# A change to a kernel

A Trainium2 kernel in raw Bass. Each change is traced through the code before it is run; then its result is given, and at the end why.

## The inputs

From the reference program:

~~~python
D_MODEL = 1024
BATCH = 1
SEQ = 512
DEPTH = 1
N_META = 16
BLOCK = 128
LEAD = BLOCK
FOX_HD = 64
FOX_HEADS = D_MODEL // FOX_HD
FOX_W = FOX_HEADS * FOX_HD
RET_HEADS = 4
RET_DK = D_MODEL // (2 * RET_HEADS)
RET_DV = 2 * RET_DK
RET_QK = RET_HEADS * RET_DK
RET_V = RET_HEADS * RET_DV
D_FF = ((8 * D_MODEL // 3 + 127) // 128) * 128
IN_SIZES = (FOX_W, FOX_W, FOX_W, FOX_HEADS, RET_QK, RET_QK, RET_V, RET_V, D_MODEL, D_MODEL)
N_IN = sum(IN_SIZES)
IN_SPLITS = [int(s) for s in np.cumsum(IN_SIZES)[:-1]]
EPS = 1e-6
GN_EPS = 1e-5
ROPE_BASE = 10000.0
FORGET_BIAS_INIT = 3.0
NEG = -1e30
_first_inputs = first_inputs
_narrow_inputs = first_inputs
DEPTH_2 = 2
GRID_W = 64
CTX_LEN = 256
HEAD_DIM = 64
NA_HEADS = 6
NA_WIN_R = 8
NA_WIN_C = 16
SG_GROUPS = 4
SG_CHUNK = 128
GQA_Q_HEADS = 6
GQA_KV_HEADS = 2
Q_BLOCK = 128
ROPE_THETA = 10000.0
D_A = NA_HEADS * HEAD_DIM
D_B = SG_GROUPS * HEAD_DIM
D_C = GQA_Q_HEADS * HEAD_DIM
D_MIX = D_A + D_B + D_C
N_MOD = 6
def setup_inputs(seed=0):
    out = dict(first_inputs(seed))
    for name, value in second_inputs(seed + 1).items():
        if name != "x":
            out[name + "_2"] = value
    return out
def setup_inputs(seed=0):
    import zlib
    import numpy as np
    out = dict(_drawn_inputs(seed))
    spreads = {}
    factors = {'b_mod_2': 4.01,
     'rpb_2': 34.637,
     'b_s_2': 35.327,
     'g_sgu_2': 39.426,
     'g_q_2': 8.0,
     'g_k_2': 8.0,
     'g_out_2': 8.0}
    for name, (base, spread) in spreads.items():
        noise = np.random.default_rng([zlib.crc32(name.encode()), seed]).standard_normal(out[name].shape)
        drawn = base * np.exp(spread * noise) if base else spread * noise
        out[name] = jnp.asarray(drawn.astype(out[name].dtype))
    for name, factor in factors.items():
        out[name] = (out[name] * factor).astype(out[name].dtype)
    return out
~~~

## The kernel

This version passes the check below. Parts that the changes do not touch are left out, as marked.

~~~python
import concourse.bass as bass
from concourse import mybir
import numpy as np
F32 = mybir.dt.float32
F32R = mybir.dt.float32r
BF16 = mybir.dt.bfloat16
U16 = mybir.dt.uint16
ACT = mybir.ActivationFunctionType
ALU = mybir.AluOpType
AX = mybir.AxisListType.X
D = 1024
KT = 8
# ... lines 13 to 22 left out
NW, AHEAD = 4, 1
# ... lines 24 to 33 left out
HEADS = [6, 7, 8, 9, 10, 11, 0, 1, 2, 3, 4, 5]
class Signal:
    def __init__(self, sem, step=1):
        self.sem, self.step, self.n, self.at, self.known = sem, step, 0, {}, False
    def did(self, *keys):
        self.n += self.step
        for k in keys:
            self.at[k] = self.n
        return self.sem, self.step
    def here(self, key):
        self.at[key] = self.n
    def of(self, key):
        return self.sem, self.at[key] if self.known else 0
    def so_far(self):
        return self.sem, self.n
class Counted:
    def then_inc(self, sem, step):
        return self
# ... lines 52 to 56 left out
    def activation(self, *a, **k):
        return Counted()
    def tensor_tensor(self, *a, **k):
        return Counted()
# ... lines 61 to 78 left out
    def dma_start(self, *a, **k):
        return Counted()
    def wait_ge(self, *a, **k):
        return None
    def preload_act_table_set(self, *a):
        return None
# ... lines 85 to 91 stand in the diff
        self.act = Signal(nc.alloc_semaphore("scalar_results"))
        self.dve = Signal(nc.alloc_semaphore("vector_results"))
        self.pool = Signal(nc.alloc_semaphore("pool_results"))
        self.w_in = [Signal(nc.alloc_semaphore(f"weight_in{i}"), 16) for i in range(NW)]
# ... lines 96 to 101 stand in the diff
        self.buffers()
# ... lines 103 to 109 stand in the diff
        return self.loads[key]
    def at(self, name, shape, dt, offset):
        assert offset % 32 == 0, (name, offset)
        size = 2 if dt in (BF16, U16) else 4
# ... lines 114 to 118 left out
    def buffers(self):
# ... lines 120 to 151 left out
        self.weight_slots("values", 2, p)
# ... lines 153 to 223 left out
        self.KSA, p = at("KSA", [128, 2, 768], F32R, p)
        self.KLA, p = at("KLA", [128, 2, 768], F32R, p)
# ... lines 226 to 230 left out
    def weight_slots(self, name, n, p):
        h, p = self.at(f"W{name}h", [128, n, 1024], F32R, p)
        l, p = self.at(f"W{name}l", [128, n, 1024], F32R, p)
        for i in range(n):
            self.slots.append((name, h[:, i, :], l[:, i, :]))
        return p
    def slot_numbers(self, name):
        return [i for i, s in enumerate(self.slots) if s[0] == name]
# ... lines 239 to 243 left out
    def w(self, i, cols):
        name, h, l = self.slots[self.slot[i]]
        return h[:, 0:cols], l[:, 0:cols]
    def w_arrived(self, i):
        return self.w_in[i % NW].sem, 16 * (i // NW + 1)
# ... lines 249 to 252 left out
    def bank(self, key):
        return self.bank_of[key]
    def fence(self, name):
        return [(s, ("bar", name)) for s in (self.mm, self.act, self.dve, self.pool)]
    def plans(self):
# ... lines 258 to 267 left out
        def loaded(i, k):
            return [(self.x_in[2 * i + k // 4], "x"), (self.const_in, "all")]
# ... lines 270 to 297 left out
    def head_keys(self, h):
        r = key_rows(h)
        return self.KA[r:r + 64, h // 2, :] if h < 6 else self.KC[r:r + 64, 0, :]
# ... lines 301 to 329 left out
class Norm:
    def __init__(self, p, id, chunks, scale, bias, dst, off, XC, SQ, PA, ready, needs):
        self.id, self.chunks, self.scale, self.bias, self.dst, self.off = id, chunks, scale, bias, dst, off
        self.XC, self.SQ, self.PA, self.ready, self.needs, self.p = XC, SQ, PA, ready, needs, p
# ... lines 334 to 349 left out
    def xc4(self, i, g):
        return self.h4(i, g) if self.dst is None else self.part(self.XC, i, 4 * g, self.off)
# ... lines 352 to 362 left out
    def out(self, i, k):
        return [(self.p.pool if k >= 4 else self.p.dve, ("low", self.id, i, k // 4))]
    def of_chunk(self, c0):
        return [i for i, c in enumerate(self.chunks) if c[0] == c0][0]
# ... lines 367 to 418 left out
def stacked_fox(p, h):
    return [(p.act, ("sk_twice", h)), (p.pool, ("sq_low", h)), (p.pool, ("sk_low", h)), (p.dve, ("sk_low", h))]
# ... lines 421 to 449 left out
def ffn_items(f, lag, gate, others=()):
    tiles = []
    for ci, (j0, nj) in enumerate(CH):
# ... lines 453 to 457 left out
    for i, x in enumerate(items):
        out.append(x)
        while n < len(others) and n * (len(items) - 24) < (i - 12) * len(others):
            out.append((others[n], 0, None))
# ... lines 462 to 465 left out
def chain(norms, i):
    out = []
    for N in norms:
        if not N.rms:
            out += [(("mean", N, i), 1.0, 0.9), (("centre", N, i), 0.5, 4.0)]
        out += [(("square", N, i), 1.0, 0.9), (("root", N, i), 0.5, 8.5 if N.dst is None else 7.5 if N.rms else 9.0)]
    return out
def woven(items, chains):
    t, pos, out = 0.0, 0, []
    at = [x[2] if x[1] is None else None for x in chains]
    todo = [list(x[0]) for x in chains]
    while pos < len(items) or any(todo):
        due = [j for j in range(len(chains)) if todo[j] and at[j] is not None and at[j] <= t]
        if due:
            j = min(due, key=lambda j: at[j])
            s, took, later = todo[j].pop(0)
            out.append(s)
            if s[0] == "root":
                out.append(("apply", *s[1:]))
# ... lines 485 to 488 left out
        if pos < len(items) and (gate is None or (not todo[gate] and at[gate] is not None and at[gate] <= t)):
            out.append(items[pos][0])
            t += items[pos][1]
            for j, x in enumerate(chains):
# ... lines 493 to 496 left out
        t = min(at[j] for j in range(len(chains)) if at[j] is not None and at[j] > t)
    return out
def last_of(items, kind, c, n):
    return max(i for i, x in enumerate(items) if x[0][0] == kind and x[0][-1] == c and (n is None or x[0][1] is n))
def first_sequence(p):
# ... lines 502 to 504 left out
    items += [(("close", "top"), 0, None), (("open", "values", [(p.mm, ("fo", "f1", 2, 7, 1))]), 0, None)]
    items += [(("rk", s, 0), 2.8, 2) for s in range(4)]
    items.append((("bar", "mix"), 0, 3))
    for s in range(4):
        items.append((("rk", s, 1), 2.8, 3))
        if s >= 2:
            items.append((("radd", s - 2), 0, None))
        if s >= 1:
            items.append((("rturn", s - 1), 0.9, None))
    items.append((("close", "values"), 0, None))
# ... lines 515 to 521 left out
def projection_items(l, gate):
    items = []
    heads = head_items(l)
    for n, (s, c) in enumerate(heads):
        if c == 2 and heads[n - 1][1] == 1:
            items.append((("bar", f"x{l}"), 0, gate(2)))
        first = all(x[0] != s for x in heads[:n])
        last = all(x[0] != s for x in heads[n + 1:])
        items.append((("qk", l, s, first, last, c), 2.8, gate(c)))
    return items + [(("tick", l, 1), 0.5, None), (("tick", l, 2), 0.5, None), (("close", "latent"), 0, None)]
def second_sequence(p):
# ... lines 533 to 537 left out
    items.append((("vectors", 1), 0, None))
# ... lines 539 to 546 left out
def latent_sequence(p, l):
# ... lines 548 to 556 left out
    items.append((("close", "top"), 0, None))
    if l == 0:
        a = p.norms["a1"]
        items.append((("open", "latent", [(p.mm, ("fo", "g0", 2, 7, 2))]), 0, None))
# ... lines 561 to 564 left out
    return woven(items, chains)
def by_columns(x):
    return x.rearrange("p (c r) -> p r c", r=8)
def by_rows(x):
# ... lines 569 to 574 stand in the diff
    def __init__(self, n, h, i, half, blocks, ready, out, add=(), bias=None, keys=()):
        self.n, self.h, self.i, self.half, self.blocks, self.ready, self.keys = n, h, i, half, blocks, ready, keys
        self.out, self.add, self.bias, self.hooks, self.head_done = out, add, bias, [], False
class FoxUnits:
    def __init__(self, p):
        self.p, self.id, self.l, self.units, self.joined, self.lag, self.slots = p, "fox", None, [], True, 2, 4
        late = fox_steps(False)
        for h in range(16):
            sel, v = p.SEL[:, h, :].bitcast(BF16), h // 2 * 128
            for i in range(4):
# ... lines 585 to 597 left out
                d.hooks = [("fox", *x[1:]) for x in late if x[0] == 4 * h + i]
                self.units.append(d)
# ... lines 600 to 629 left out
class LatentUnits:
    def __init__(self, p, l):
        self.p, self.id, self.l, self.PT, self.units, self.joined, self.lag = p, f"l{l}", l, p.PTA, [], False, 2
        self.slots = 3
        self.last, self.out_by = {}, {}
# ... lines 635 to 642 stand in the diff
                    V, half, col = p.VA[:, :, h // 2 * 128:h // 2 * 128 + 128], h % 2, h * 64
                    context = [V[:, 3, :], V[:, 4, :]]
                else:
# ... lines 646 to 662 left out
                head.append(Unit(m, h, i, half, blocks, ready, out, (), bias, keys))
                if h in (5, 11):
                    self.out_by[i, 0 if h == 5 else 2] = len(self.units) + i
            self.units += head
            self.last[h] = len(self.units) - 1
            if h < 5:
                head[0].hooks.append(("bias_load", h + 1))
                head[3].hooks.append(("bias_add", h + 1))
# ... lines 671 to 677 stand in the diff
                    if j < 2 * nz:
                        head[i].hooks.append(("squares", j // 2, 1 + j % 2))
            if h == 11:
                head[3].hooks.append(("bias_add", 0))
            if h == 5:
                head[0].hooks.append(("root", 6, 18))
                for i in (1, 2, 3):
                    for j in range(nz)[2 * i - 2:2 * i]:
                        head[i].hooks += [("scale", j, 1), ("scale", j, 2)]
        self.units[nz].hooks.append(("gate_guess",))
        self.units[nz + 1].hooks.append(("gate_root",))
        for i in range(nz):
            self.units[i].hooks.append(("gate_stats", i))
            self.units[nz + 1 + i].hooks.append(("gate_scale", i))
            self.units[nz + 3 + i].hooks.append(("gating", i))
            self.units[nz + 3 + i].hooks.append(("gated", i))
    def qk(self, d, a, z):
        p, s, ks, c = self.p, d.h % 2, key_slot(d.h), d.i * 128
        return p.QSA[:, s, c:c + 128], p.KSA[:, ks, a:z], p.KLA[:, ks, a:z]
    def exps(self, u, a, z):
        return self.p.PbA[:, u % 3, a:z]
class Engine:
    def __init__(self, p):
        self.p = p
    def begin(self, e):
        self.e, self.used, self.next, self.fin, self.tile, self.partial = e, 0, 0, set(), {}, []
    def get(self, name, idx, cols, raw=False):
        i = self.used
        self.used += 1
        if len(self.p.order) == i:
            self.p.order.append((name, idx, cols, raw))
        assert self.p.order[i] == (name, idx, cols, raw)
# ... lines 710 to 714 left out
    def ahead(self):
        order, before = self.p.order, self.p.before
        while self.next < len(order) and self.next <= self.used + AHEAD:
            i = self.next
            if not order[i][3]:
                if before[i] is not None and before[i] not in self.fin:
# ... lines 721 to 727 left out
    def partial_sum(self, N, kind, i):
        n = len(self.partial)
        self.partial.append((kind, N.id, i))
# ... lines 731 to 734 left out
class TensorE(Engine):
    def begin(self, e):
# ... lines 737 to 739 left out
        self.parts, self.turn = {}, {}
    def take(self, key, *freed, n=1, part=None):
        if self.divided:
            of = self.parts[part]
# ... lines 744 to 753 left out
            self.free[i] = []
        self.free[b] = list(freed)
        if n == 2:
# ... lines 757 to 765 stand in the diff
    def mm3(self, o, wh, wl, xh, xl, first, last):
        self.e.matmul(o, wh, xh, start=first, stop=False)
        self.e.matmul(o, wh, xl, start=False, stop=False)
        return self.e.matmul(o, wl, xh, start=False, stop=last)
    def get(self, name, idx, cols, raw=False):
        i = super().get(name, idx, cols, raw)
        if not raw:
            n, self.empty = self.empty[0], self.empty[1:]
            self.p.slot[i], self.p.before[i] = n, self.held.get(n)
            self.p.opened[i] = self.events.pop(n, [])
# ... lines 776 to 779 left out
    def finished(self, i):
        self.fin.add(i)
        if not self.p.order[i][3] and self.p.slot[i] not in self.closed:
            self.empty = self.empty + [self.p.slot[i]]
# ... lines 784 to 792 left out
    def lin(self, name, idx, kt, X, off, chunks, key, freed, ready=None, first=0):
# ... lines 794 to 798 left out
        for c, (c0, n) in enumerate(chunks):
            b = self.take((*key, c), freed(c))
            for k in ks:
                for s, x in ready(c0, n, k) if ready else ():
# ... lines 803 to 808 left out
    def lin_tok(self, name, g, X, tiles, key, freed, ready=None):
# ... lines 810 to 812 left out
        for i, c0 in enumerate(tiles):
            b = self.take((*key, i), freed(i))
            for k in range(8):
                if i == 0 and k % 4 == 0:
                    e.wait_ge(*p.lo.of(u[k // 4]))
                for s, x in ready(c0, 128, k) if ready else ():
# ... lines 819 to 828 left out
    def tile_item(self, name, idx, kt, X, off, at, key, freed, first, last, ready=None, start=0):
# ... lines 830 to 838 left out
        for j in range(kt):
            k = (start + j) % kt
            for s, x in ready(k) if ready else ():
# ... lines 842 to 911 left out
    def mean(self, N, i):
        p, e = self.p, self.e
        b = self.take(("mean", N.id, i), (p.act, ("mean", N.id, i)))
        for g in (0, 1):
            for k in range(4 * g, 4 * g + 4):
                for s, x in N.ready(i, k):
# ... lines 918 to 920 left out
    def total(self, N, kind, i, *freed):
        p, e = self.p, self.e
        x, before = self.partial_sum(N, kind, i)
# ... lines 924 to 940 left out
    def ret_turn(self, s):
        p = self.p
        nm, m, chs = ret_item(s)
        for c, (c0, n) in enumerate(chs):
            self.rope(p.PRM, p.rot(s, c), n, ("r", s, c), [(p.act, ("rot", s, c))])
    def rope(self, perm, src, n, key, ready):
        p, e = self.p, self.e
        b = self.take(("rope", *key), (p.dve, ("sin", *key)))
        for s, x in ready:
            e.wait_ge(*s.of(x))
        e.matmul(p.psb(b, n), perm, src, start=True, stop=True).then_inc(*p.mm.did(("rope", *key)))
    def features(self, src, tiles, cols, key, freed, ready=None):
        p, e = self.p, self.e
        for f in cols:
            b = self.take((*key, f), freed(f))
            for s, x in ready(f) if ready else ():
                e.wait_ge(*s.of(x))
            for j, i in enumerate(tiles):
# ... lines 959 to 1005 left out
    def fox(self):
# ... lines 1007 to 1017 left out
        self.divide([0, 1, 0, 1], [3, 7])
# ... lines 1019 to 1057 left out
    def attention(self, A):
        n = len(A.units)
        for u in range(n + A.lag + 1):
# ... lines 1061 to 1066 left out
            if not A.joined and u > A.lag:
                self.values(A, u - A.lag - 1)
    def scores(self, A, u):
        p, e = self.p, self.e
        d = A.units[u]
        for hook in d.hooks:
            self.hook(A, *hook)
        b = self.take(("a", A.id, u), (p.act, ("exp", A.id, u)), n=2 if d.n > 512 else 1,
                      part="a" if A.joined or d.h >= 6 else "a1")
        for s, x in d.ready:
            e.wait_ge(*s.of(x))
        for a, z, k in d.keys:
            extra = [x for x in d.add if a <= x[2] < z]
            q, high, low = A.qk(d, k, k + z - a)
            e.matmul(p.psb2(b, a, z), q, high, start=True, stop=False)
            t = e.matmul(p.psb2(b, a, z), q, low, start=False, stop=not extra)
            for x in extra:
                t = e.matmul(p.psb2(b, x[2], x[3]), x[0], x[1], start=False, stop=x is extra[-1])
        t.then_inc(*p.mm.did(("a", A.id, u)))
    def turned(self, A, u):
        p, e = self.p, self.e
        d = A.units[u]
        if A.joined:
            b = self.take(("b", A.id, u), (p.act, ("pt", A.id, u)), n=2, part="b")
            e.wait_ge(*p.dve.of(("scaled", A.id, u)))
            for j, c in enumerate(d.blocks):
                e.transpose(p.psb2(b, j * 128, j * 128 + 128), A.exps(u, c, c + 128), p.IDF)
            t = e.transpose(p.psb2(b, 512, 640, NMETA), A.exps(u, 0, NMETA), p.IDF)
        else:
            one = len(d.blocks) <= 4
            b = self.take(("b", A.id, u), (p.act, ("pt", A.id, u)), n=1 if one else 2, part="b1" if one else "b")
            e.wait_ge(*p.act.of(("exp", A.id, u)))
            for j, (c, r, v) in enumerate(d.blocks):
                t = e.transpose(p.psb2(b, j * 128, j * 128 + 128), A.exps(u, c, c + 128), p.IDF)
        t.then_inc(*p.mm.did(("b", A.id, u)))
    def values(self, A, u):
        p, e = self.p, self.e
        d = A.units[u]
        b = self.take(("c", A.id, u), (p.dve, ("o", A.id, u)), part="c")
        e.wait_ge(*p.act.of(("pt", A.id, u)))
        n = len(d.blocks)
        for j, (c, r, v) in enumerate(d.blocks):
            t = e.matmul(p.psb(b, 128), A.PT[0:r, u % 2, j * 128:j * 128 + 128], v, start=j == 0, stop=j == n - 1)
        t.then_inc(*p.mm.did(("c", A.id, u)))
    def head_values(self, A, u):
# ... lines 1112 to 1116 left out
        for n, (r, w, x, a, z) in enumerate(steps):
            t = e.matmul(p.PS[r:r + 64, b, a:z], w, x, start=n < 2, stop=n >= len(steps) - 2)
        t.then_inc(*p.mm.did(("c", A.id, h)))
    def mix(self):
        p, e = self.p, self.e
        for br, (wg, wo, Y) in enumerate((("w_ga", "w_of", p.YAs), ("w_gb", "w_or", p.YBs))):
# ... lines 1123 to 1168 left out
    def value_turn(self, l, m):
# ... lines 1170 to 1173 left out
        for j, (a, z) in enumerate(VALUE_TILES if m < 3 else PLAIN_TILES):
# ... lines 1175 to 1179 left out
            if f == "mean":
                self.head_mean(l, t, c)
            elif f == "turn":
                self.rope(p.PAX, p.qk_out(l, t, c), 512, ("x", l, t), [(p.dve, ("hs", l, t, c))])
# ... lines 1184 to 1192 stand in the diff
    def output(self, l):
        p = self.p
        for ci in (1, 0) if l == 0 else (0,):
            tiles = range(4) if ci == 0 else (4, 5)
            self.features(p.OT, tiles, (3, 4, 5, 6, 7, 0, 1, 2), ("of", l, ci), lambda f: (p.dve, ("of", l, ci, f)),
                          lambda f: [(p.scaled_by(f)[0], ("scaled", l, tiles[-1], p.scaled_by(f)[1]))])
# ... lines 1199 to 1211 left out
class ScalarE(Engine):
# ... lines 1213 to 1215 left out
    def split(self, i):
        p, e = self.p, self.e
        cols = p.order[i][2]
        e.wait_ge(*p.w_arrived(i))
        if p.before[i] is not None:
            e.wait_ge(*p.mm.of(("w", p.before[i])))
        for s, x in p.opened[i]:
            e.wait_ge(*s.of(x))
        e.activation(p.w(i, cols)[0], p.Wf[:, i % NW, 0:cols], ACT.Copy).then_inc(*p.hi.did(i))
# ... lines 1225 to 1239 left out
    def step(self, what, *a):
# ... lines 1241 to 1293 left out
        elif what == "qk":
# ... lines 1295 to 1301 left out
            e.activation(p.qk_third(l, s, c), src, ACT.Copy,
                         scale=mul if g is None else 1.0).then_inc(
# ... lines 1304 to 1307 left out
    def evacuate(self, N, kind, key, i):
        p, e = self.p, self.e
        x, before = self.partial_sum(N, kind, i)
        e.wait_ge(*p.mm.of((key, N.id, i)))
        if before:
            e.wait_ge(*p.mm.of(before))
        e.activation(N.PA[:, x, 0:N.n(i)], p.psb(p.bank((key, N.id, i)), N.n(i)), ACT.Copy, scale=32.0).then_inc(
            *p.act.did((key, N.id, i)))
    def squares(self, N, i):
        p, e = self.p, self.e
        for g in (0, 1):
            if N.rms:
                for k in range(4 * g, 4 * g + 4):
                    for s, x in N.ready(i, k):
# ... lines 1322 to 1343 left out
    def apply(self, N, i):
# ... lines 1345 to 1348 left out
        for g in (0, 1):
            if N.rms:
                e.wait_ge(*p.dve.of(("xn", N.id, i, 4 * g + 3)))
            else:
# ... lines 1353 to 1356 left out
                if N.dst is None:
                    continue
                e.wait_ge(*p.act.of(("end", N.id, i, 4 * g + 3)))
            e.activation(N.to4(i, g, 0), N.xc4(i, g), ACT.Copy).then_inc(*p.act.did(("high", N.id, i, g)))
# ... lines 1361 to 1368 left out
    def hidden_high(self, f, j, c):
# ... lines 1370 to 1375 left out
        e.activation(f.hidden(j - j0, c)[0], f.tm(c), ACT.Copy).then_inc(*p.act.did(("hid_high", f.tag, j, c)))
    def rotated(self, s, c):
# ... lines 1378 to 1380 left out
        e.activation(p.rot(s, c), p.psb(p.bank(("rot", s, c)), n), ACT.Copy).then_inc(*p.act.did(("rot", s, c)))
    def retention(self):
# ... lines 1383 to 1393 left out
        for u in range(17):
# ... lines 1395 to 1403 left out
            if u >= 1:
# ... lines 1405 to 1407 left out
                e.activation(p.YT[:, i, h * 256:h * 256 + 256], p.psb(p.bank(("ro", u - 1)), 256), ACT.Copy).then_inc(
# ... lines 1409 to 1413 left out
    def values_out(self, dst, key, n, base, meta=False):
        p, e = self.p, self.e
        for i in range(1, n, 2):
            e.wait_ge(*p.mm.of((*key, i)))
            e.activation(dst[:, i, base:base + 256], p.psb(p.bank((*key, i)), 256), ACT.Copy).then_inc(
                *p.act.did((*key, i)))
    def fox(self):
# ... lines 1421 to 1424 left out
        for c, (c0, n) in enumerate(TWO):
# ... lines 1426 to 1459 left out
    def project(self, which, m, i, k0, k1):
# ... lines 1461 to 1472 left out
        e.activation(o, p.psb(p.bank(("pr", which, m, i)), n), ACT.Copy).then_inc(*p.act.did(("pr", which, m, i)))
        e.wait_ge(*p.act.of(("pr", which, m, i)))
        before = fox_before(which, m, i)
        if before:
            e.wait_ge(*p.mm.of(("ms", *before)))
# ... lines 1478 to 1480 left out
    def root(self, which, m, i):
# ... lines 1482 to 1484 left out
        before = fox_before(which, m, i)
        if before:
            e.wait_ge(*p.dve.of(("scale", *before)))
        self.guess(r, p.psb(p.bank(("ms", which, m, i)), FOX_CH[which][i][1]), 1e-6, ("mguess", which, m, i))
    def stack(self, h):
# ... lines 1490 to 1497 left out
        e.activation(p.QS[r0:r0 + 64, s, :], q, ACT.Copy).then_inc(*p.act.did(("sq_high", h)))
        e.activation(p.KS[r0:r0 + 64, s, :], k, ACT.Copy).then_inc(*p.act.did(("sk_high", h)))
        e.activation(p.KS[o:o + 64, s, :], k, ACT.Copy).then_inc(*p.act.did(("sk_twice", h)))
    def attention(self, A):
        self.log_tables()
        n = len(A.units)
        for u in range(n + A.lag):
            if u < n:
                for hook in A.units[u].hooks:
# ... lines 1507 to 1522 left out
    def turned(self, A, u):
# ... lines 1524 to 1528 left out
        if A.joined:
# ... lines 1530 to 1532 left out
            e.activation(whole, p.psb2(b, 0, n), ACT.Copy).then_inc(*p.act.did())
            e.activation(rest, p.psb2(b, 512, 640, NMETA), ACT.Copy).then_inc(*p.act.did(("pt", A.id, u)))
# ... lines 1535 to 1537 left out
        e.activation(A.PT[:, u % 2, 0:n], p.psb2(b, 0, n), ACT.Copy).then_inc(*p.act.did(("pt", A.id, u)))
    def hook(self, A, f, *a):
        if f == "fox":
            self.fox_step(*a)
        elif f == "queries":
# ... lines 1543 to 1550 stand in the diff
            self.group_squares(A.l, *a)
        elif f == "root":
            self.group_root(A.l, *a)
        elif f == "scale" and a[1] == 2:
            self.group_scale(A.l, *a)
    def halves(self, src, dst, key):
        p, e = self.p, self.e
        for k in range(8):
            e.activation(dst[:, k, :], src[:, k, :], ACT.Copy).then_inc(*p.act.did((*key, k)))
    def mix(self):
        p, e = self.p, self.e
        for br, (wg, wo, Y, S, G) in enumerate((("w_ga", "w_of", p.YAs, p.YA, p.GT),
# ... lines 1563 to 1565 left out
            for m in range(8):
# ... lines 1567 to 1574 left out
                if br:
# ... lines 1576 to 1578 left out
                    e.activation(p.MX[0][:, m, :], p.M1[:, m, :], ACT.Copy).then_inc(*p.act.did(("mhigh", m)))
            if br == 0:
                self.bar("m1")
    def projections(self, l):
        p, e = self.p, self.e
        for s in range(3, 16):
# ... lines 1585 to 1592 left out
            if s < 10:
                for c, (c0, n) in enumerate(chs):
# ... lines 1595 to 1598 left out
                    e.activation(o, src, ACT.Copy,
                                 scale=mul if g is None else 1.0).then_inc(*p.act.did(("qk", l, s, c)))
            elif s < 14:
# ... lines 1602 to 1605 left out
                e.activation(by_columns(p.VT[:, m % 3, 0:512]), by_rows(p.psb(p.bank(("v", l, m, 0)))),
                             ACT.Copy).then_inc(*p.act.did(("v", l, m, 0)))
# ... lines 1608 to 1617 left out
    def value_tiles(self, l, m):
# ... lines 1619 to 1621 left out
        if m == 3:
            e.activation(p.VC[:, 4:6, :], p.psb2(b, 512, 768).rearrange("p (t n) -> p t n", n=128),
                         ACT.Copy).then_inc(*p.act.did(("vt", l, m)))
            return
        e.activation(p.VA[:, 4, m * 128:m * 128 + 128], p.psb2(b, 512, 640), ACT.Copy).then_inc(*p.act.did())
        e.activation(p.VA[0:64, 5:7, m * 128:m * 128 + 128],
                     p.psb2(b, 640, 896, 64).rearrange("p (t n) -> p t n", n=128), ACT.Copy).then_inc(
# ... lines 1629 to 1633 left out
    def head_square(self, l, s, c):
# ... lines 1635 to 1637 left out
        before = qk_before(l, s, c)
        if before:
            e.wait_ge(*p.mm.of(("hm", *before)))
# ... lines 1641 to 1646 left out
    def latent_queries(self, l, h):
        p, e = self.p, self.e
        r0, nq = 64 * (h % 2), 768 - 256 * l
        n = HEADS.index(h)
        A = p.latent_units[l]
        if n >= 2:
# ... lines 1653 to 1668 stand in the diff
        e.wait_ge(*p.dve.of(("zag", l, nz - 1)))
        self.guess(p.SM[:, 60:60 + nz], p.zvar(l), 1e-6, ("zguess", l))
    def group_squares(self, l, i, g):
        p, e = self.p, self.e
        a, z = GR[g]
        A = p.latent_units[l]
# ... lines 1675 to 1684 left out
    def group_scale(self, l, i, g):
# ... lines 1686 to 1688 left out
        e.activation(o, o, ACT.Copy, scale=p.SM[:, 72 + 6 * g + i:73 + 6 * g + i]).then_inc(
            *p.act.did(("scaled", l, i, g)))
    def latent_attention(self, l):
        p = self.p
        self.fence(f"qkv{l}")
        self.sq_last = None
        self.latent_queries(l, 6)
        self.latent_keys(l, 6)
        self.latent_second_keys(l, 6)
        self.attention(p.latent_units[l])
        self.bar(f"att{l}")
    def output(self, l):
        p, e = self.p, self.e
        nz = 6 - 2 * l
        self.fence(f"att{l}")
# ... lines 1704 to 1706 left out
        for ci in (1, 0) if l == 0 else (0,):
            c0, n = QS[l][ci]
            for f in (3, 4, 5, 6, 7, 0, 1, 2):
                e.wait_ge(*p.mm.of(("of", l, ci, f)))
                o, src = p.O[0][:, f, c0 - 16:c0 - 16 + n], p.psb(p.bank(("of", l, ci, f)), n)
                if n == 512 and f not in (3, 4):
                    o, src = by_rows(o), by_columns(src)
                e.activation(o, src, ACT.Copy,
# ... lines 1715 to 1731 left out
class VectorE(Engine):
# ... lines 1733 to 1735 left out
    def split(self, i):
        p, e = self.p, self.e
        cols = p.order[i][2]
        h, l = p.w(i, cols)
        e.wait_ge(*p.hi.of(i))
        e.tensor_tensor(l, p.Wf[:, i % NW, 0:cols], h.bitcast(F32), ALU.subtract).then_inc(*p.lo.did(i))
# ... lines 1742 to 1834 left out
    def newton(self, x, y, t, ready, mul, key):
        e, dve = self.e, self.p.dve
        e.wait_ge(*ready)
# ... lines 1838 to 1843 left out
    def centre(self, N, i):
# ... lines 1845 to 1847 left out
        for g in (0, 1):
            e.tensor_tensor(N.xc4(i, g), N.h4(i, g), N.wide(p.psb(b, N.n(i)), i), ALU.subtract).then_inc(
# ... lines 1850 to 1858 left out
    def apply(self, N, i):
# ... lines 1860 to 1869 left out
        if N.dst is not None:
            e.wait_ge(*p.act.of(("high", N.id, i, 0)))
            e.tensor_tensor(N.to4(i, 0, 1), N.xc4(i, 0), N.to4(i, 0, 0).bitcast(F32), ALU.subtract).then_inc(
                *p.dve.did(("low", N.id, i, 0)))
# ... lines 1874 to 1903 left out
    def ret_turn(self, s):
        p = self.p
        for c, (c0, n) in enumerate(ret_item(s)[2]):
# ... lines 1907 to 1909 left out
    def ret_add(self, s):
        p = self.p
        for c, (c0, n) in enumerate(ret_item(s)[2]):
            self.rope_add(p.rot(s, c), p.RT[:, ret_slot(s, c), 0:n], ("r", s, c))
    def rope(self, n, col, sin, rt, key, ready):
        p, e = self.p, self.e
        e.wait_ge(*p.mm.of(("rope", *key)))
        for s, x in ready:
# ... lines 1918 to 1974 left out
    def ret_norm(self, u):
# ... lines 1976 to 1989 left out
        for j in range(4):
            yt = p.YT[:, j, h * 256:h * 256 + 256]
            e.tensor_scalar(yt, yt, p.AG[:, h, j, 0:1], y[:, j:j + 1], ALU.subtract, ALU.mult).then_inc(
                *p.dve.did(("gn", h, j)))
    def fox(self):
# ... lines 1995 to 2001 left out
        e.scalar_tensor_tensor(s_, u_, -1.0, az, ALU.add, ALU.subtract).then_inc(*dve.did("f2"))
# ... lines 2003 to 2008 left out
        e.tensor_tensor(r_, r_, s_, ALU.subtract).then_inc(*dve.did("f5"))
        e.wait_ge(*dve.of("f5"))
        e.scalar_tensor_tensor(r_, z, 0.0, r_, ALU.min, ALU.subtract).then_inc(*dve.did("f6"))
# ... lines 2012 to 2020 left out
        e.tensor_tensor(s_, s_, p.CP[0:16, :], ALU.subtract).then_inc(*dve.did("f11"))
# ... lines 2022 to 2026 left out
        e.tensor_tensor(s_, s_, u_, ALU.subtract).then_inc(*dve.did("f14"))
# ... lines 2028 to 2054 left out
    def stack(self, h):
# ... lines 2056 to 2058 left out
        e.wait_ge(*p.act.of(("sk_high", h)))
        e.tensor_tensor(p.KL[o:o + 64, s, :], p.K[r0:r0 + 64, m % 2, :], p.KS[r0:r0 + 64, s, :].bitcast(F32),
                        ALU.subtract).then_inc(*p.dve.did(("sk_low", h)))
# ... lines 2062 to 2066 left out
    def root(self, which, m, i):
# ... lines 2068 to 2070 left out
        before = fox_before(which, m, i)
        if before:
            e.wait_ge(*p.dve.of(("scale", *before)))
# ... lines 2074 to 2098 left out
    def maximum(self, A, u):
        p, e = self.p, self.e
        d = A.units[u]
        for hook in d.hooks:
# ... lines 2103 to 2105 left out
        if d.bias is not None:
# ... lines 2107 to 2140 left out
        e.wait_ge(*p.mm.of(("c", A.id, u)))
        e.wait_ge(*p.dve.of(("rc", A.id, u)))
        e.tensor_scalar(d.out, p.psb2(p.bank(("c", A.id, u)), 64 * d.half, 64 * d.half + 64),
                        p.SM[:, 8 + 2 * (u % 4):9 + 2 * (u % 4)], None, ALU.mult).then_inc(*p.dve.did(("o", A.id, u)))
# ... lines 2145 to 2152 stand in the diff
            self.gate_root(A.l)
        elif f == "gate_scale":
            self.gate_scale(A.l, a[0])
# ... lines 2156 to 2159 left out
    def lows(self, src, Y, key, high):
        p, e = self.p, self.e
        for k in range(8):
            e.wait_ge(*p.act.of((*high, k)))
            e.tensor_tensor(Y[1][:, k, :], src[:, k, :], Y[0][:, k, :].bitcast(F32), ALU.subtract).then_inc(
                *p.dve.did((*key, k)))
    def mix(self):
        p, e = self.p, self.e
        for br, (wg, wo, Y, S, G) in enumerate((("w_ga", "w_of", p.YAs, p.YA, p.GT),
# ... lines 2169 to 2171 left out
            for m in range(8):
# ... lines 2173 to 2185 left out
                e.tensor_tensor(p.MX[1][:, m, :], p.M1[:, m, :], p.MX[0][:, m, :].bitcast(F32),
                                ALU.subtract).then_inc(*p.dve.did(("mlow", m)))
# ... lines 2188 to 2242 left out
    def latent_low_queries(self, l, h):
        p, e = self.p, self.e
        nq = 768 - 256 * l
        e.wait_ge(*p.act.of(("sq_high", l, h)))
        e.tensor_tensor(p.QSA[64:128, 0, 0:nq], p.QC[0:64, 0, 0:nq], p.QSA[0:64, 0, 0:nq].bitcast(F32),
# ... lines 2248 to 2259 stand in the diff
        e.bn_stats(st, p.ZV[:, i, :]).then_inc(*p.dve.did(("zst", l, i)))
        e.wait_ge(*p.dve.of(("zst", l, i)))
        e.bn_aggr(p.SM[:, 48 + 2 * i:50 + 2 * i], st).then_inc(*p.dve.did(("zag", l, i)))
# ... lines 2263 to 2270 left out
    def gate_scale(self, l, i):
        p, e = self.p, self.e
        zv = p.ZV[:, i, :]
        e.tensor_scalar(zv, zv, p.SM[:, 48 + 2 * i:49 + 2 * i], p.SM[:, 60 + i:61 + i], ALU.subtract,
# ... lines 2275 to 2291 left out
        self.newton(p.SM[:, 32 + a:32 + z], p.SM[:, 72 + a:72 + z], p.SM[:, 50 + a:50 + z],
                    p.act.of(("ggroup", l, a)), 1.0, ("gr", l, a))
        p.dve.here(("grecip", l, a))
    def latent_attention(self, l):
        p = self.p
        self.fence(f"qkv{l}")
        self.latent_low_queries(l, 6)
        self.latent_low_keys(l, 6)
        self.attention(p.latent_units[l])
        self.bar(f"att{l}")
    def output(self, l):
        p, e = self.p, self.e
        nz = 6 - 2 * l
        self.group_root(l, 0, 6)
# ... lines 2306 to 2308 left out
        for ci in (1, 0) if l == 0 else (0,):
            c0, n = QS[l][ci]
            for f in (3, 4, 5, 6, 7, 0, 1, 2):
                e.wait_ge(*p.act.of(("of_high", l, ci, f)))
                o = p.O[1][:, f, c0 - 16:c0 - 16 + n]
                high = p.O[0][:, f, c0 - 16:c0 - 16 + n].bitcast(F32)
                src = p.psb(p.bank(("of", l, ci, f)), n)
                if n == 512 and f not in (3, 4):
                    o, high, src = by_rows(o), by_rows(high), by_columns(src)
                e.scalar_tensor_tensor(o, src, p.vec(f"gout{l}", f), high, ALU.mult, ALU.subtract).then_inc(
# ... lines 2319 to 2332 left out
class PoolE(Engine):
# ... lines 2334 to 2339 left out
    def step(self, what, *a):
        p, e = self.p, self.e
        if what == "fb":
# ... lines 2343 to 2346 left out
            e.tensor_tensor(hl, f.tm(c), hh.bitcast(F32), ALU.subtract).then_inc(*p.pool.did(("hid", f.tag, j, c)))
# ... lines 2348 to 2368 left out
    def lows(self, N, i):
        if N.dst is None:
            return
        p, e = self.p, self.e
        e.wait_ge(*p.act.of(("high", N.id, i, 1)))
        e.tensor_tensor(N.to4(i, 1, 1), N.xc4(i, 1), N.to4(i, 1, 0).bitcast(F32), ALU.subtract).then_inc(
            *p.pool.did(("low", N.id, i, 1)))
# ... lines 2376 to 2379 left out
    def ret_turn(self, s):
        p = self.p
        for c, (c0, n) in enumerate(ret_item(s)[2]):
# ... lines 2383 to 2426 left out
    def stack(self, h):
# ... lines 2428 to 2432 left out
        e.tensor_tensor(p.QS[o:o + 64, s, :], p.Q[r0:r0 + 64, m % 2, :], p.QS[r0:r0 + 64, s, :].bitcast(F32),
                        ALU.subtract).then_inc(*p.pool.did(("sq_low", h)))
        e.wait_ge(*p.act.of(("sk_high", h)))
        e.wait_ge(*p.pool.so_far())
        e.tensor_tensor(p.KL[r0:r0 + 64, s, :], p.K[r0:r0 + 64, m % 2, :], p.KS[r0:r0 + 64, s, :].bitcast(F32),
                        ALU.subtract).then_inc(*p.pool.did(("sk_low", h)))
    def attention(self, A):
        for d in A.units:
            for hook in d.hooks:
                self.hook(A, *hook)
    def hook(self, A, f, *a):
# ... lines 2444 to 2447 left out
        elif f == "keys":
            self.latent_low_keys(A.l, *a)
# ... lines 2450 to 2474 left out
    def latent_low_queries(self, l, h):
# ... lines 2476 to 2481 left out
        e.tensor_tensor(p.QSA[o:o + 64, h % 2, 0:nq], q, p.QSA[r0:r0 + 64, h % 2, 0:nq].bitcast(F32),
                        ALU.subtract).then_inc(*p.pool.did(("sq_low", l, h)))
    def latent_low_keys(self, l, h):
        p, e = self.p, self.e
        if key_rows(h) is not None:
            r, s = key_rows(h), key_slot(h)
            e.wait_ge(*p.act.of(("sk_high", l, h)))
            e.wait_ge(*p.pool.so_far())
            e.tensor_tensor(p.KLA[r:r + 64, s, :], p.head_keys(h), p.KSA[r:r + 64, s, :].bitcast(F32),
                            ALU.subtract).then_inc(*p.pool.did(("sk_low", l, h)))
# ... lines 2492 to 2515 left out
    def latent_attention(self, l):
        p = self.p
        self.fence(f"qkv{l}")
        self.latent_low_keys(l, 6)
# ... lines 2520 to 2522 left out
    def program(self, e):
        self.begin(e)
        p = self.p
        for i in range(4):
            e.wait_ge(*p.x_in[i].of("x"))
# ... lines 2528 to 2538 left out
class SyncE(Engine):
    def weight(self, i):
        p, e = self.p, self.e
        name, idx, cols, raw = p.order[i]
        src = p.A[name]
        for j in idx:
            src = src[j]
        if i >= NW:
            if p.order[i - NW][3]:
                e.wait_ge(*p.dve.of(("w", i - NW)))
# ... lines 2549 to 2554 stand in the diff
        for i in range(4):
# ... lines 2556 to 2561 stand in the diff
            for k in range(0, 8, 2):
                e.wait_ge(*p.act.of(("end", "d1", i, k + 1)))
                e.dma_start(p.out[:, k:k + 2, c0 - 16:c0 - 16 + n], p.H[:, k:k + 2, c0:c0 + n]).then_inc(
                    *p.stored.did("all"))
        e.wait_ge(*p.stored.of("all"))
# ... lines 2567 to 2626 left out
def _layout(i):
# ... lines 2628 to 2641 left out
    w = i["w_in"][0]
    at, parts = 0, {}
    for n, s in (("fq", 1024), ("fk", 1024), ("fv", 1024), ("ff", 16), ("rq", 512), ("rk", 512), ("rv", 1024),
                 ("rg", 1024), ("ga", 1024), ("gb", 1024)):
        parts[n] = w[:, at:at + s]
        at += s
    parts["ff"] = np.pad(parts["ff"], ((0, 0), (0, 112)))
    for n, v in parts.items():
        a["w_" + n] = tm(v) if n in ("fv", "rv") else fm(v)
    a["w_of"], a["w_or"], a["w_out"] = fm(i["w_o_fox"][0]), fm(i["w_o_ret"][0]), fm(i["w_out"][0])
    for t, wi, wo in (("f1", i["w_ffn1_in"][0], i["w_ffn1_out"][0]), ("f2", i["w_ffn2_in"][0], i["w_ffn2_out"][0]),
# ... lines 2653 to 2655 left out
        for c, (j0, nj) in enumerate(CH):
# ... lines 2657 to 2705 left out
    A = {k[3:]: nc.dram_tensor(k, v.shape, mybir.dt.from_np(v.dtype), kind="ExternalInput").ap()
         for k, v in arrays.items()}
# ... lines 2708 to 2712 left out
~~~

## The check

Each version is built for the chip and then run in the instruction-level simulator with its race detector on. The run must end, and the outputs must be finite and agree with the reference within bounds. A version can fail by a data race, a semaphore race, a deadlock, NaN or inf, wrong values, a read of memory that it has not written, or a refusal by the build. The simulator fills memory that was never written with NaN and refuses most reads of bytes that still belong to an earlier tile.

## Change 1, to the kernel above

~~~diff
--- before.py
+++ after.py
@@ -85,7 +85,7 @@
 class Shared:
     def __init__(self, nc, A, out):
         self.nc, self.A, self.out = nc, A, out
-        self.order, self.bank_of, self.slot, self.before, self.opened = [], {}, {}, {}, {}
+        self.order, self.bank_of, self.slot, self.before, self.opened, self.attends = [], {}, {}, {}, {}, {}
         self.mm = Signal(nc.alloc_semaphore("matmuls"))
         self.hi = Signal(nc.alloc_semaphore("weight_high"))
         self.lo = Signal(nc.alloc_semaphore("weight_low"))
@@ -96,6 +96,7 @@
         self.x_in = [Signal(nc.alloc_semaphore(f"x_in{i}"), 16) for i in range(4)]
         self.const_in = Signal(nc.alloc_semaphore("const_in"), 16)
         self.ctx_in = Signal(nc.alloc_semaphore("ctx_in"), 16)
+        self.copied = [Signal(nc.alloc_semaphore(f"copied_{x}"), 16) for x in ("high", "low")]
         self.stored = Signal(nc.alloc_semaphore("stored"), 16)
         self.loads = {}
         self.PS = nc.alloc_psum_tensor("PS", [128, 8, 512], F32)
@@ -103,7 +104,7 @@
         self.plans()
     def signals(self):
         return [self.mm, self.hi, self.lo, self.act, self.dve, self.pool, self.const_in, self.ctx_in,
-                self.stored, *self.w_in, *self.x_in, *self.loads.values()]
+                *self.copied, self.stored, *self.w_in, *self.x_in, *self.loads.values()]
     def load(self, key):
         if key not in self.loads:
             self.loads[key] = Signal(self.nc.alloc_semaphore("load_" + "_".join(map(str, key))), 16)
@@ -569,6 +570,9 @@
     return x.rearrange("p (r c) -> p r c", c=64)
 def key_rows(h):
     return 64 * (h % 2) if h < 6 else 64 * (h % 6 // 3) if h % 3 == 0 else None
+def second_keys(p, l, h):
+    by = [p.act, p.dve] if h == 6 else p.copied
+    return [(by[0], ("sk_twice", l, h)), (by[1], ("sk_low", l, h))]
 def key_slot(h):
     return h % 2 if h < 6 else h // 3 % 2
 class Unit:
@@ -635,8 +639,8 @@
         nz = 6 - 2 * l
         for n, h in enumerate(HEADS):
             kh = h if h < 6 else 3 * (h // 3)
-            ready = [(p.dve if h == 6 else p.pool, ("sq_low", l, h)), (p.act, ("sk_twice", l, kh)),
-                     (p.pool, ("sk_low", l, kh)), (p.dve, ("sk_low", l, kh))]
+            ready = [(p.dve if h == 6 else p.pool, ("sq_low", l, h)), (p.act, ("sk_high", l, kh)),
+                     (p.pool, ("sk_low", l, kh)), *second_keys(p, l, kh)]
             head = []
             for i in range(nz):
                 if h < 6:
@@ -671,7 +675,6 @@
             if n < 11:
                 head[0].hooks.append(("queries", HEADS[n + 1]))
                 head[1].hooks.append(("keys", HEADS[n + 1]))
-                head[2].hooks.append(("second_keys", HEADS[n + 1]))
             if 1 <= h <= 4:
                 for i in range(4):
                     j = 4 * (h - 1) + i
@@ -757,9 +760,9 @@
             self.free[b + 1] = list(freed)
         self.p.bank_of[key] = b
         return b
-    def divide(self, a, others):
+    def divide(self, a, others, c=(6,)):
         self.divided = True
-        self.parts = {"a": a, "a1": [0, 1, 2, 3], "b": [4], "b1": [4, 5], "c": [6], None: others}
+        self.parts = {"a": a, "a1": [0, 1, 2, 3], "b": [4], "b1": [4, 5], "c": c, None: others}
         self.turn = {x: 0 for x in self.parts}
     def undivide(self):
         self.divided, self.bank = False, 0
@@ -1184,9 +1187,10 @@
     def latent_attention(self, l):
         p, e = self.p, self.e
         A = p.latent_units[l]
+        p.attends[self.used + AHEAD + 1] = l
         for s in (p.act, p.dve, p.pool):
             e.wait_ge(*s.of(("bar", f"qkv{l}")))
-        self.divide([0, 2], [7])
+        self.divide([0, 2], [7], [6, 7])
         self.attention(A)
         self.undivide()
         self.bar(f"att{l}")
@@ -1543,8 +1547,6 @@
             self.latent_queries(A.l, *a)
         elif f == "keys":
             self.latent_keys(A.l, *a)
-        elif f == "second_keys":
-            self.latent_second_keys(A.l, *a)
         elif f == "gate_guess":
             self.gate_guess(A.l)
         elif f == "squares":
@@ -1653,16 +1655,15 @@
             e.wait_ge(*p.mm.of(("a", A.id, A.last[HEADS[n - 2]])))
         q = (p.QA if h < 6 else p.QC)[r0:r0 + 64, h % 6 // 2, 0:nq]
         e.activation(p.QSA[r0:r0 + 64, h % 2, 0:nq], q, ACT.Copy).then_inc(*p.act.did(("sq_high", l, h)))
+    def latent_second_keys(self, l, h):
+        p, e = self.p, self.e
+        o, s = 64 - key_rows(h), key_slot(h)
+        e.activation(p.KSA[o:o + 64, s, :], p.head_keys(h), ACT.Copy).then_inc(*p.act.did(("sk_twice", l, h)))
     def latent_keys(self, l, h):
         p, e = self.p, self.e
         if key_rows(h) is not None:
             r, s = key_rows(h), key_slot(h)
             e.activation(p.KSA[r:r + 64, s, :], p.head_keys(h), ACT.Copy).then_inc(*p.act.did(("sk_high", l, h)))
-    def latent_second_keys(self, l, h):
-        p, e = self.p, self.e
-        if key_rows(h) is not None:
-            o, s = 64 - key_rows(h), key_slot(h)
-            e.activation(p.KSA[o:o + 64, s, :], p.head_keys(h), ACT.Copy).then_inc(*p.act.did(("sk_twice", l, h)))
     def gate_guess(self, l):
         p, e = self.p, self.e
         nz = 6 - 2 * l
@@ -2145,8 +2146,6 @@
     def hook(self, A, f, *a):
         if f == "fox":
             self.fox_step(*a)
-        elif f == "second_keys":
-            self.latent_low_keys(A.l, *a)
         elif f == "gate_stats":
             self.gate_stats(A.l, *a)
         elif f == "gate_root":
@@ -2248,12 +2247,11 @@
                         ALU.subtract).then_inc(*p.dve.did(("sq_low", l, h)))
     def latent_low_keys(self, l, h):
         p, e = self.p, self.e
-        if key_rows(h) is not None:
-            r, s = key_rows(h), key_slot(h)
-            o = 64 - r
-            e.wait_ge(*p.act.of(("sk_high", l, h)))
-            e.tensor_tensor(p.KLA[o:o + 64, s, :], p.head_keys(h), p.KSA[r:r + 64, s, :].bitcast(F32),
-                            ALU.subtract).then_inc(*p.dve.did(("sk_low", l, h)))
+        r, s = key_rows(h), key_slot(h)
+        o = 64 - r
+        e.wait_ge(*p.act.of(("sk_high", l, h)))
+        e.tensor_tensor(p.KLA[o:o + 64, s, :], p.head_keys(h), p.KSA[r:r + 64, s, :].bitcast(F32),
+                        ALU.subtract).then_inc(*p.dve.did(("sk_low", l, h)))
     def gate_stats(self, l, i):
         p, e = self.p, self.e
         st = p.SM[:, 32 + 6 * (i % 2):38 + 6 * (i % 2)]
@@ -2549,6 +2547,18 @@
             else:
                 e.wait_ge(*p.lo.of(i - NW))
         e.dma_start(p.Wf[:, i % NW, 0:cols], src).then_inc(*p.w_in[i % NW].did(i))
+    def second_keys(self, l):
+        p, e = self.p, self.e
+        for n, h in enumerate(HEADS):
+            if key_rows(h) is not None and h != 6:
+                r, s = key_rows(h), key_slot(h)
+                o = 64 - r
+                e.wait_ge(*p.act.of(("sk_high", l, h)))
+                e.dma_start(p.KSA[o:o + 64, s, :].bitcast(F32), p.KSA[r:r + 64, s, :].bitcast(F32)).then_inc(
+                    *p.copied[0].did(("sk_twice", l, h)))
+                e.wait_ge(*p.pool.of(("sk_low", l, h)))
+                e.dma_start(p.KLA[o:o + 64, s, :].bitcast(F32), p.KLA[r:r + 64, s, :].bitcast(F32)).then_inc(
+                    *p.copied[1].did(("sk_low", l, h)))
     def program(self, e):
         self.begin(e)
         p = self.p
@@ -2556,6 +2566,8 @@
             k, (c0, n) = 4 * (i % 2), TWO[i // 2]
             e.dma_start(p.H[:, k:k + 4, c0:c0 + n], p.A["x0"][:, k:k + 4, c0:c0 + n]).then_inc(*p.x_in[i].did("x"))
         for i in range(len(p.order)):
+            if i in p.attends:
+                self.second_keys(p.attends[i])
             self.weight(i)
         d1 = p.norms["d1"]
         for i, (c0, n) in enumerate(d1.chunks):
~~~

### Trace

1. The diff, hunk by hunk.
 - `Shared` gains the dict `attends`.
 - Two semaphores `copied_high` and `copied_low` (step 16) are added and listed in `signals()`.
 - A module function `second_keys` chooses act/dve for head 6 and `copied` for the others. `LatentUnits` uses it in `ready` and loses the `second_keys` hook.
 - `divide` gets a parameter `c`. Latent attention passes `[6, 7]`, while `others` stays `[7]`.
 - TensorE records `p.attends[self.used + AHEAD + 1] = l`.
 - ScalarE and VectorE lose the `second_keys` hook branch. Their methods lose the guard and serve head 6 only.
 - SyncE gets `second_keys`, with SBUF-to-SBUF DMAs on KSA and KLA, called in the weight loop.

2. Which heads have keys? `key_rows(h)` is not None for h < 6 and for 6 and 9. In the order of `HEADS` (6,7,8,9,10,11,0..5), SyncE copies 9,0,1,2,3,4,5. In `ready`, kh is 6 for 6..8, 9 for 9..11, and h itself below 6. Each kh other than 6 therefore has one copy in each list, and the key names `("sk_twice", l, h)` and `("sk_low", l, h)` match those in `did`. For head 6, `latent_attention` on ScalarE still calls `latent_second_keys(l, 6)` and on VectorE `latent_low_keys(l, 6)`. `key_rows(6)` is 0, so dropping the guards is harmless. No emitter of the removed hook remains.

3. Are the copied bytes right? For h=9, r=64, s=1, o=0. The DMA moves KSA[64:128,1,:] to KSA[0:64,1,:] after `p.act.of(("sk_high", l, 9))`. The KLA copy waits for `p.pool.of(("sk_low", l, 9))`, which PoolE's `latent_low_keys` increments after `head_keys - KSA[r]`. The removed VectorE instruction computed that same difference into o, so the values are equal. Both sides are bitcast to F32, so no cast occurs; the Trainium skill ties casts in DMA to the GpSimd queue, and none is needed here. Dim 0 is 64 partitions and the later dim 768 contiguous words: legal, and few descriptors.

4. Can a copy overwrite keys that are still being read? Slot 0 holds 6, then 0,2,4; slot 1 holds 9, then 1,3,5. For h=1 (n=7), slot 1 was last read by heads 9,10,11 (n=3..5). ScalarE's `latent_queries(1)`, hooked on unit 0 of head 0, waits on `A.last[HEADS[5]]`, the scores of head 11. Then `latent_keys(1)`, hooked on unit 1, writes `sk_high`, which SyncE awaits. For h=2 (n=8), slot 0 was read by head 0 (n=6), and the wait is on HEADS[6]=0. For h=5 (n=11), slot 1 was read by 3 (n=9), and the wait is on HEADS[9]=3. For h=9, slot 1 is free in this layer and behind `fence("qkv…")`. The order carries through act to the DMA.

5. Can a later writer of half r overtake the DMA that reads it? The scores of head h wait for both copies in `d.ready`, and the next writer of that slot waits for those scores. The DMA's read is complete by then. After the last head, the scores of 5 have consumed the copies before `bar("att…")`, so reuse of the buffer is covered as well.

6. One semaphore serves several DMAs. Can two be in flight, so that 16k is met by mixed increments? The skill's DMA page warns of exactly this. Values per layer on each semaphore are 16 for 9, 32 for 0, and so on to 112 for 5; layer 1 goes from 128 to 224. Take head 0 (32) and head 1 (48). The DMA for 1 waits for `sk_high` of 1, emitted at unit 1 of head 0 on ScalarE. Before it in that queue comes `exp` of unit 0 of head 0, which needs matmul `("a", …)` of that unit, whose `ready` waits for copied ≥ 32 on TensorE. Hence the copies of 0 have landed before those of 1 are issued. The exp lines are left out, but the hook loop visits units in order and unit 0's exp is a score consumer. The 9-to-0 gap is longer, and layer 1 starts after layer 0's bar. The semaphores stay ordered.

7. Does SyncE block a weight that is needed first? At TensorE's entry to attention let `used` be U. `ahead` runs while `self.next <= self.used + AHEAD`, so at most index U+1 is split before more weights are taken. The copies stand before weight U+2. Weight U+1 waits only for `lo` of U-3, already used. With U=20, weights 20 and 21 go out, then the copies, then 22, which no engine can split before attention ends. The copies wait on ScalarE and PoolE hooks inside attention, which wait for no weight. If the index equalled `len(order)` the copies would be dropped, but output and feed-forward weights follow both layers. `attends` is filled by TensorE along with `order`, which SyncE already relies on.

8. Bank 7 now belongs to both `c` and part None. Does sharing collide? `take` keeps `free` per bank (`self.free[b] = list(freed)`, cleared after its waits), not per part. A None user therefore waits for `("o", …)` of the last c in bank 7, and the reverse holds too. Values alternate: unit 0 in 6, unit 1 in 7. Each c group is opened and closed within `values`, so no foreign `start` falls inside it.

9. Could that sharing make a cycle? At iteration u TensorE runs the hooks of u, then values of u-3 (`u - A.lag - 1`, lag 2). A hook taking bank 7 at u may wait for `o` of u-4, whose matmul was issued at iteration u-1. A cycle needs VectorE to do `o(u-4)` only after its own hook at u, such as gating. With VectorE trailing like TensorE's loop, `o(u-4)` falls in its iteration u-1, earlier. VectorE's loop and TensorE's hook body are left out, so this stays an open possibility that no printed line supports.

10. `signals()` contains the new semaphores, so the `known` switch and any reset between the two emissions reach them. On the first pass `of` returns 0 without a lookup, so emission order raises no key error.

11. Weighing: the riskiest new access is the DMA into KSA/KLA half o under shared semaphores. It is closed by `e.wait_ge(*p.act.of(("sk_high", l, h)))` together with `latent_queries`' wait on `HEADS[n - 2]` and the `ready` waits on TensorE. The remaining doubt is the bank 7 wait order of step 9, a possible hang. The forecast is that the version will pass.

Verdict before the run: it passes the check (chance of passing: 77 in 100).

### Result

The version passed the check.

## Why change 1 passed

A near version failed with a semaphore race:

~~~text
SemaphoreRace: PE (I-21284) waits for semaphore $116 copied >= 16, which can be met by SP (I-838) (incremented it to 16) and also by SP (I-840) (incremented it to 32): on hardware the wait may pass after either.
~~~

From that version to this one (the hunks that bear on the fault; 4 others are left out):

~~~diff
--- before.py
+++ after.py
@@ -97,5 +97,5 @@
         self.const_in = Signal(nc.alloc_semaphore("const_in"), 16)
         self.ctx_in = Signal(nc.alloc_semaphore("ctx_in"), 16)
-        self.copied = Signal(nc.alloc_semaphore("copied"), 16)
+        self.copied = [Signal(nc.alloc_semaphore(f"copied_{x}"), 16) for x in ("high", "low")]
         self.stored = Signal(nc.alloc_semaphore("stored"), 16)
         self.loads = {}
@@ -105,5 +105,5 @@
     def signals(self):
         return [self.mm, self.hi, self.lo, self.act, self.dve, self.pool, self.const_in, self.ctx_in,
-                self.copied, self.stored, *self.w_in, *self.x_in, *self.loads.values()]
+                *self.copied, self.stored, *self.w_in, *self.x_in, *self.loads.values()]
     def load(self, key):
         if key not in self.loads:
@@ -571,4 +571,7 @@
 def key_rows(h):
     return 64 * (h % 2) if h < 6 else 64 * (h % 6 // 3) if h % 3 == 0 else None
+def second_keys(p, l, h):
+    by = [p.act, p.dve] if h == 6 else p.copied
+    return [(by[0], ("sk_twice", l, h)), (by[1], ("sk_low", l, h))]
 def key_slot(h):
     return h % 2 if h < 6 else h // 3 % 2
@@ -638,5 +641,5 @@
             kh = h if h < 6 else 3 * (h // 3)
             ready = [(p.dve if h == 6 else p.pool, ("sq_low", l, h)), (p.act, ("sk_high", l, kh)),
-                     (p.pool, ("sk_low", l, kh)), (p.copied, ("sk_high", l, kh)), (p.copied, ("sk_low", l, kh))]
+                     (p.pool, ("sk_low", l, kh)), *second_keys(p, l, kh)]
             head = []
             for i in range(nz):
@@ -2535,13 +2551,13 @@
         p, e = self.p, self.e
         for n, h in enumerate(HEADS):
-            if key_rows(h) is not None:
+            if key_rows(h) is not None and h != 6:
                 r, s = key_rows(h), key_slot(h)
                 o = 64 - r
                 e.wait_ge(*p.act.of(("sk_high", l, h)))
                 e.dma_start(p.KSA[o:o + 64, s, :].bitcast(F32), p.KSA[r:r + 64, s, :].bitcast(F32)).then_inc(
-                    *p.copied.did(("sk_high", l, h)))
+                    *p.copied[0].did(("sk_twice", l, h)))
                 e.wait_ge(*p.pool.of(("sk_low", l, h)))
                 e.dma_start(p.KLA[o:o + 64, s, :].bitcast(F32), p.KLA[r:r + 64, s, :].bitcast(F32)).then_inc(
-                    *p.copied.did(("sk_low", l, h)))
+                    *p.copied[1].did(("sk_low", l, h)))
     def program(self, e):
         self.begin(e)
~~~

The place most easily broken is the completion count of the new DMAs that SyncE issues back to back. For each head `second_keys` starts the KSA copy and then, after only `e.wait_ge(*p.pool.of(("sk_low", l, h)))`, the KLA copy; nothing there waits for the first to land.

In the near version both incremented one `copied`. PE's wait for `copied >= 16` could be met by SP's I-838 (to 16) or I-840 (to 32), exactly what the message says. The deciding rule is in the message, and the Trainium skill's DMA page supports it: two DMAs in flight on one semaphore let partial completions of the later fill the count of the earlier.

The passing version keeps `copied_high` and `copied_low`, one for each copy. Two successive copies on one semaphore belong to different heads, and the later head's `sk_high` comes from a hook on unit 1 of the preceding head in `HEADS`. For adjacent copied heads, unit 0's scores already waited for the earlier copies through `*second_keys(p, l, kh)`. ScalarE reaching the later hook behind those scores rests on left-out lines of its `attention`, so that link is likely.

Head 6 was also moved back to ScalarE and VectorE; whether the split alone would pass was not run.

On a chip. No chip run of this version is shown, and a pass in the simulator leaves that open.

The trace in hindsight. Step 6 decided it: it asked whether one semaphore could have two copies in flight and ordered head 1's copies behind head 0's through the scores' waits. Its values recount: seven copies per layer and semaphore, 16 to 112, then 128 to 224. It did not name the pair the split separates, the KSA and KLA copies of one head.

Step 6 rests partly on left-out ScalarE lines, as it says; steps 8 and 9 rest on left-out lines of `take`, of VectorE's loop and of TensorE's hooks. The pass settles step 9's doubt for the check: bank 7, shared by `c` and None, gave no deadlock.

To carry over. When copies move from engines to DMAs issued back to back, check each wait for less than the total of one completion semaphore: each later DMA on it must be ordered behind that wait or behind the increments that the wait counts. `stored`, which the printed lines await only at its total, needs no such order.
